# Modulation sums partly moved to the tensor engine, and a reworked drain and epilogue for the output projection

A Trainium2 kernel in Tile, reviewed for correctness before it was run.

## The reference

~~~python
import math
import jax, jax.numpy as jnp
from jax import lax
import numpy as np
D_MODEL = 1024
BATCH = 1
SEQ = 1024
DEPTH = 1
CHUNK = 64
Q_BLOCK = 128
SSM_WIDTH = 1024
SSM_GROUP = 16
SSM_GROUPS = SSM_WIDTH // SSM_GROUP
SSM_STATE = 64
DT_MIN = 1e-3
DT_MAX = 1e-1
MLA_HEADS = 16
QK_NOPE = 64
QK_ROPE = 32
V_HEAD = 64
Q_LORA = 256
KV_LORA = 256
MLA_WIDTH = MLA_HEADS * V_HEAD
ROPE_BASE = 10000.0
EPS = 1e-6
IN_SPLITS = (SSM_WIDTH, SSM_WIDTH, Q_LORA, KV_LORA, QK_ROPE, MLA_WIDTH, D_MODEL, D_MODEL)
IN_WIDTH = sum(IN_SPLITS)
kernel_name = "hybrid_s5_mla_gated_block"
def _rmsnorm(x, g):
    xf = x.astype(jnp.float32)
    y = xf * lax.rsqrt(jnp.mean(xf * xf, axis=-1, keepdims=True) + EPS)
    return (y * g.astype(jnp.float32)).astype(x.dtype)
def _cmul(ar, ai, br, bi):
    return ar * br - ai * bi, ar * bi + ai * br
def _ssm_branch(u, log_dt, a_re, a_im, b_re, b_im, c_re, c_im, d_skip):
    f32 = jnp.float32
    out_dtype = u.dtype
    bsz, seq, _ = u.shape
    n_chunks = seq // CHUNK
    u = u.astype(f32).reshape(bsz, n_chunks, CHUNK, SSM_GROUPS, SSM_GROUP)
    u = jnp.moveaxis(u, 1, 0)
    dt = jnp.exp(log_dt.astype(f32))[:, None]
    lr, li = a_re.astype(f32), a_im.astype(f32)
    mag = jnp.exp(lr * dt)
    abar_re, abar_im = mag * jnp.cos(li * dt), mag * jnp.sin(li * dt)
    den = lr * lr + li * li
    nr, ni = abar_re - 1.0, abar_im
    fr = (nr * lr + ni * li) / den
    fi = (ni * lr - nr * li) / den
    br, bi = b_re.astype(f32), b_im.astype(f32)
    bbar_re, bbar_im = _cmul(fr[..., None], fi[..., None], br, bi)
    cr_w, ci_w = c_re.astype(f32), c_im.astype(f32)
    d = d_skip.astype(f32).reshape(SSM_GROUPS, SSM_GROUP)
    def combine(e1, e2):
        a1r, a1i, b1r, b1i = e1
        a2r, a2i, b2r, b2i = e2
        ar, ai = _cmul(a2r, a2i, a1r, a1i)
        xr, xi = _cmul(a2r, a2i, b1r, b1i)
        return ar, ai, xr + b2r, xi + b2i
    def chunk_step(carry, u_c):
        sr, si = carry
        bur = jnp.einsum('btgp,gnp->btgn', u_c, bbar_re)
        bui = jnp.einsum('btgp,gnp->btgn', u_c, bbar_im)
        ar = jnp.broadcast_to(abar_re, bur.shape)
        ai = jnp.broadcast_to(abar_im, bur.shape)
        pr, pi_, xr, xi = lax.associative_scan(combine, (ar, ai, bur, bui), axis=1)
        cr, ci = _cmul(pr, pi_, sr[:, None], si[:, None])
        xr, xi = xr + cr, xi + ci
        y = (jnp.einsum('btgn,gpn->btgp', xr, cr_w)
             - jnp.einsum('btgn,gpn->btgp', xi, ci_w) + d * u_c)
        return (xr[:, -1], xi[:, -1]), y
    init = (jnp.zeros((bsz, SSM_GROUPS, SSM_STATE), f32),
            jnp.zeros((bsz, SSM_GROUPS, SSM_STATE), f32))
    _, ys = lax.scan(chunk_step, init, u)
    return jnp.moveaxis(ys, 0, 1).reshape(bsz, seq, SSM_WIDTH).astype(out_dtype)
def _rope(t, cos, sin):
    half = t.shape[-1] // 2
    t1, t2 = t[..., :half], t[..., half:]
    return jnp.concatenate([t1 * cos - t2 * sin, t2 * cos + t1 * sin], axis=-1).astype(t.dtype)
def _mla_branch(q_lat, kv_lat, k_rope, positions, g_q_norm, w_q_up, g_kv_norm, w_kv_up):
    bsz, seq, _ = q_lat.shape
    q = (_rmsnorm(q_lat, g_q_norm) @ w_q_up).reshape(bsz, seq, MLA_HEADS, QK_NOPE + QK_ROPE)
    q_nope, q_rope = q[..., :QK_NOPE], q[..., QK_NOPE:]
    kv = (_rmsnorm(kv_lat, g_kv_norm) @ w_kv_up).reshape(bsz, seq, MLA_HEADS, QK_NOPE + V_HEAD)
    k_nope, v = kv[..., :QK_NOPE], kv[..., QK_NOPE:]
    inv_freq = ROPE_BASE ** (-jnp.arange(0, QK_ROPE, 2, dtype=jnp.float32) / QK_ROPE)
    ang = positions.astype(jnp.float32)[..., None] * inv_freq
    cos, sin = jnp.cos(ang), jnp.sin(ang)
    q_rope = _rope(q_rope, cos[:, :, None], sin[:, :, None])
    k_rope = _rope(k_rope, cos, sin)
    n_blk = seq // Q_BLOCK
    key_chunk = jnp.arange(seq) // CHUNK
    scale = (QK_NOPE + QK_ROPE) ** -0.5
    def to_blocks(t):
        return jnp.moveaxis(t.reshape(bsz, n_blk, Q_BLOCK, *t.shape[2:]), 1, 0)
    def attend(args):
        qn, qr, blk = args
        s = (jnp.einsum('bqhd,bkhd->bhqk', qn, k_nope)
             + jnp.einsum('bqhr,bkr->bhqk', qr, k_rope)).astype(jnp.float32) * scale
        q_chunk = (blk * Q_BLOCK + jnp.arange(Q_BLOCK)) // CHUNK
        mask = key_chunk[None, :] <= q_chunk[:, None]
        p = jax.nn.softmax(jnp.where(mask, s, -jnp.inf), axis=-1).astype(v.dtype)
        return jnp.einsum('bhqk,bkhd->bqhd', p, v)
    o = lax.map(attend, (to_blocks(q_nope), to_blocks(q_rope), jnp.arange(n_blk)))
    return jnp.moveaxis(o, 0, 1).reshape(bsz, seq, MLA_WIDTH)
def setup_inputs(seed: int = 0) -> dict:
    key = jax.random.key(seed)
    ks = jax.random.split(key, 25)
    f32 = jnp.float32
    def nrm(k, shape, scale):
        return jax.random.normal(k, shape, f32) * scale
    positions = (jax.random.randint(ks[2], (BATCH, 1), 0, 2048, dtype=jnp.int32)
                 + jnp.arange(SEQ, dtype=jnp.int32)[None, :])
    return {
        "x": nrm(ks[0], (BATCH, SEQ, D_MODEL), 1.0),
        "c": nrm(ks[1], (BATCH, D_MODEL), 1.0),
        "positions": positions,
        "w_ada": nrm(ks[3], (DEPTH, D_MODEL, 3 * D_MODEL), 0.5 * D_MODEL ** -0.5),
        "b_ada": nrm(ks[4], (DEPTH, 3 * D_MODEL), 0.01),
        "g_pre": 1.0 + nrm(ks[5], (DEPTH, D_MODEL), 0.01),
        "w_in": nrm(ks[6], (DEPTH, D_MODEL, IN_WIDTH), D_MODEL ** -0.5),
        "ssm_log_dt": jax.random.uniform(ks[7], (DEPTH, SSM_GROUPS), f32,
                                         math.log(DT_MIN), math.log(DT_MAX)),
        "ssm_a_re": -0.5 + nrm(ks[8], (DEPTH, SSM_GROUPS, SSM_STATE), 0.01),
        "ssm_a_im": (jnp.pi * jnp.arange(SSM_STATE, dtype=f32)
                     + nrm(ks[9], (DEPTH, SSM_GROUPS, SSM_STATE), 0.01)),
        "ssm_b_re": nrm(ks[10], (DEPTH, SSM_GROUPS, SSM_STATE, SSM_GROUP), (2 * SSM_GROUP) ** -0.5),
        "ssm_b_im": nrm(ks[11], (DEPTH, SSM_GROUPS, SSM_STATE, SSM_GROUP), (2 * SSM_GROUP) ** -0.5),
        "ssm_c_re": nrm(ks[12], (DEPTH, SSM_GROUPS, SSM_GROUP, SSM_STATE), (2 * SSM_STATE) ** -0.5),
        "ssm_c_im": nrm(ks[13], (DEPTH, SSM_GROUPS, SSM_GROUP, SSM_STATE), (2 * SSM_STATE) ** -0.5),
        "ssm_d": nrm(ks[14], (DEPTH, SSM_WIDTH), 0.5),
        "w_glu": nrm(ks[15], (DEPTH, SSM_WIDTH, 2 * SSM_WIDTH), SSM_WIDTH ** -0.5),
        "b_glu": nrm(ks[16], (DEPTH, 2 * SSM_WIDTH), 0.01),
        "g_q_norm": 1.0 + nrm(ks[17], (DEPTH, Q_LORA), 0.01),
        "w_q_up": nrm(ks[18], (DEPTH, Q_LORA, MLA_HEADS * (QK_NOPE + QK_ROPE)), Q_LORA ** -0.5),
        "g_kv_norm": 1.0 + nrm(ks[19], (DEPTH, KV_LORA), 0.01),
        "w_kv_up": nrm(ks[20], (DEPTH, KV_LORA, MLA_HEADS * (QK_NOPE + V_HEAD)), KV_LORA ** -0.5),
        "w_br_ssm": nrm(ks[21], (DEPTH, SSM_WIDTH, D_MODEL), SSM_WIDTH ** -0.5),
        "w_br_mla": nrm(ks[22], (DEPTH, MLA_WIDTH, D_MODEL), MLA_WIDTH ** -0.5),
        "w_out": nrm(ks[23], (DEPTH, D_MODEL, D_MODEL), D_MODEL ** -0.5),
        "g_post": 1.0 + nrm(ks[24], (DEPTH, D_MODEL), 0.01),
    }
def reference(x, c, positions, w_ada, b_ada, g_pre, w_in, ssm_log_dt, ssm_a_re, ssm_a_im,
              ssm_b_re, ssm_b_im, ssm_c_re, ssm_c_im, ssm_d, w_glu, b_glu, g_q_norm, w_q_up,
              g_kv_norm, w_kv_up, w_br_ssm, w_br_mla, w_out, g_post):
    split_at = np.cumsum(IN_SPLITS)[:-1].tolist()
    for l in range(DEPTH):
        mod = c @ w_ada[l] + b_ada[l]
        shift, scale, gate = jnp.split(mod, 3, axis=-1)
        h = _rmsnorm(x, g_pre[l]) * (1.0 + scale[:, None]) + shift[:, None]
        proj = h @ w_in[l]
        u_s, z_s, q_lat, kv_lat, k_rope, z_m, gl_s, gl_m = jnp.split(proj, split_at, axis=-1)
        y_s = _ssm_branch(u_s, ssm_log_dt[l], ssm_a_re[l], ssm_a_im[l], ssm_b_re[l],
                          ssm_b_im[l], ssm_c_re[l], ssm_c_im[l], ssm_d[l])
        glu_a, glu_b = jnp.split(jax.nn.gelu(y_s) @ w_glu[l] + b_glu[l], 2, axis=-1)
        y_s = ((glu_a * jax.nn.sigmoid(glu_b)) * jax.nn.silu(z_s)) @ w_br_ssm[l]
        y_m = _mla_branch(q_lat, kv_lat, k_rope, positions, g_q_norm[l], w_q_up[l],
                          g_kv_norm[l], w_kv_up[l])
        y_m = (y_m * jax.nn.silu(z_m)) @ w_br_mla[l]
        merged = jax.nn.sigmoid(gl_s) * y_s + jax.nn.sigmoid(gl_m) * y_m
        out = merged @ w_out[l]
        x = x + gate[:, None] * _rmsnorm(out, g_post[l])
    return x
_drawn_inputs = setup_inputs
def setup_inputs(seed=0):
    import zlib
    import numpy as np
    out = dict(_drawn_inputs(seed))
    spreads = {}
    factors = {'b_ada': 4.171,
     'g_pre': 8.0,
     'ssm_a_re': 200.0,
     'b_glu': 61.463,
     'g_q_norm': 8.0,
     'g_kv_norm': 8.0,
     'g_post': 200.0,
     'ssm_log_dt': 35.232,
     'ssm_a_im': 33.888,
     'ssm_b_re': 47.064,
     'ssm_b_im': 46.704,
     'ssm_c_re': 46.984,
     'ssm_c_im': 46.96}
    for name, (base, spread) in spreads.items():
        noise = np.random.default_rng([zlib.crc32(name.encode()), seed]).standard_normal(out[name].shape)
        drawn = base * np.exp(spread * noise) if base else spread * noise
        out[name] = __import__('jax').numpy.asarray(drawn.astype(out[name].dtype))
    for name, factor in factors.items():
        out[name] = (out[name] * factor).astype(out[name].dtype)
    return out
~~~

## The kernel before

This version passed the check below.

Parts that the change does not touch are left out, as marked.

~~~python
import itertools
from contextlib import ExitStack
import numpy as np
import concourse.bass as bass
import concourse.tile as tile
from concourse import mybir
F32 = mybir.dt.float32
F32R = mybir.dt.float32r
I32 = mybir.dt.int32
AF = mybir.ActivationFunctionType
ALU = mybir.AluOpType
AX = mybir.AxisListType
PSUM = bass.MemoryType.PSUM
DRAM = bass.MemoryType.DRAM
S = 1024
D = 1024
KT = 8
G = 64
NS = 64
GP = 16
NB = 8
GB = 8
GH = 4
NH = 16
L = 8
PER_SLOT = (5, 5, 4) * 8
AHEAD = 2
LAG = 4
ASIDE = 3
W1, W2 = 2, 2
U_FIRST = 3
N_DEFER = 4
LATE_GATES = 2
HEADS = 16
EPS = 1e-6
SCALE = 96.0 ** -0.5
MAGIC = 12582912.0
BIG = 2.0 ** 100
# ... lines 39 to 42 left out
PI_LO = 3.1415925
HALF_PI = 1.5707963267948966
# ... lines 45 to 52 left out
TWO_PI = _two_pi_parts()
C_C, C_BADA, C_GPRE, C_BGLU, C_GQ, C_GKV = 0, 8, 32, 40, 56, 58
C_INVF = 60
N_COLS = 76
N_ROT = 32
NC = 128
def _body(ctx, tc, a, out):
    nc = tc.nc
    V, A, P, T = nc.vector, nc.scalar, nc.gpsimd, nc.tensor
    HALF = (slice(0, 512), slice(512, 1024))
    base = ctx.enter_context(tc.tile_pool(name="base", bufs=1))
    pools = {"raw": 3, "half": 4}
    h_ctx = ExitStack()
    evp = h_ctx.enter_context(tc.tile_pool(name="evp", bufs=5, side="right"))
    dram = ctx.enter_context(tc.tile_pool(name="dram", bufs=1, space=DRAM))
    ps_ctx = ExitStack()
    ps = ps_ctx.enter_context(tc.tile_pool(name="ps", bufs=3, space=PSUM))
    cols = base.tile([128, N_COLS], F32, name="cols")
    nc.sync.dma_start(out=cols, in_=a["cols"])
    ident = base.tile([128, 128], F32, name="ident")
    nc.sync.dma_start(out=ident, in_=a["ident"])
    ones = base.tile([128, 128], F32, name="ones")
    P.memset(ones, 1.0)
    half_pi = base.tile([128, 1], F32, name="half_pi")
    P.memset(half_pi, HALF_PI)
    zero1 = base.tile([128, 1], F32, name="zero1")
    P.memset(zero1, 0.0)
    def ev(name="ev"):
        return evp.tile([128, S], F32, tag="ev", name=name)
    def load_raw(src):
        raw = pools["w"].tile([128, KT, 128], F32, tag="wraw", name="wraw", bufs=pools["raw"])
# ... lines 84 to 87 left out
    def split_half(raw, eng=V):
        n = raw.shape[1]
        hi = pools["w"].tile([128, 4, 128], F32R, tag="whi", name="whi", bufs=pools["half"])[:, 0:n]
        lo = pools["w"].tile([128, 4, 128], F32R, tag="wlo", name="wlo", bufs=pools["half"])[:, 0:n]
# ... lines 92 to 101 left out
    def gemm(out_ps, whi, wlo, rhi, rlo, nk):
        for k in range(nk):
            for j, (w, r) in enumerate(((whi, rhi), (wlo, rhi), (whi, rlo))):
                for h in range(2):
                    c = slice(h * 512, h * 512 + 512)
                    T.matmul(out_ps[:, c], w[k], r[:, k, c],
                             start=(k == 0 and j == 0), stop=(k == nk - 1 and j == 2))
    def pair(pool, nk, name, **kw):
        hi = pool.tile([128, nk, S], F32R, name=name + "_hi", **kw)
        lo = pool.tile([128, nk, S], F32R, name=name + "_lo", **kw)
# ... lines 112 to 114 left out
    def rstd_steps(pool, ssq, n, name):
        w = ssq.shape[1]
        v = pool.tile([128, w], F32, tag="rs_v", name=name + "v", bufs=2)
        r = pool.tile([128, w], F32, tag="rs_r", name=name + "r", bufs=2)
        q = pool.tile([128, w], F32, tag="rs_q", name=name + "q", bufs=2)
# ... lines 120 to 129 left out
    def sbank(name):
        return ps.tile([128, 512], F32, tag="S", name=name, bufs=2)
    def token_sums(sq, name):
        t = sbank(name)
        for i in range(8):
            T.matmul(t[:, i:i + 1], sq[:, i * 128:i * 128 + 128], ones[:, 0:1], start=True, stop=True)
        return t[:, 0:8]
    def row_bcast(r, name):
# ... lines 138 to 140 left out
        t = ps.tile([128, S], F32, tag="A", name=name)
        for h in range(2):
            T.matmul(t[:, h * 512:h * 512 + 512], ones, dg[:, 4 * h:4 * h + 4, :], start=True, stop=True)
        return t
    def exact_exp(pool, dst, x, shape, name):
        k = pool.tile(shape, F32, tag="ee_k", name=name + "k")
        ki = pool.tile(shape, I32, tag="ee_i", name=name + "i")
        r = pool.tile(shape, F32, tag="ee_r", name=name + "r")
        p = pool.tile(shape, F32, tag="ee_p", name=name + "p")
        m = pool.tile(shape, F32, tag="ee_m", name=name + "m")
# ... lines 151 to 168 left out
    def reduce_angle(pool, r, shape, name):
        k = ev(name + "k") if pool is None else pool.tile(shape, F32, tag="ra_k", name=name + "k")
# ... lines 171 to 176 left out
    def sin_cos(pool, sin, cos, r, shape, name):
        ab = ev(name + "abs") if pool is None else pool.tile(shape, F32, tag="ra_k", name=name + "abs")
# ... lines 179 to 181 left out
    u_d = [dram.tile([L, 128, 128], F32, name=f"u_d{b}") for b in range(NB)]
    y_d = [dram.tile([L, 128, 128], F32, name=f"y_d{b}") for b in range(NB)]
    gate_d = {k: [dram.tile([128, S], F32, name=f"{k}_d{m}") for m in range(8)] for k in ("zs", "zm", "gs", "gm")}
    h_d = [dram.tile([128, S], F32, name=f"h_d{k}") for k in range(KT)]
    lat_d = [dram.tile([128, S], F32, name=f"lat_d{k}") for k in range(5)]
    pools["w"] = h_ctx.enter_context(tc.tile_pool(name="wp", bufs=2, side="right"))
    hp_ctx = ExitStack()
    hp = hp_ctx.enter_context(tc.tile_pool(name="hp", bufs=1, side="right"))
    h_hi = [hp.tile([128, S], F32R, name=f"h_hi{k}") for k in range(KT)]
    h_lo = [hp.tile([128, S], F32R, name=f"h_lo{k}") for k in range(KT)]
    sp_ctx = ExitStack()
    sp = sp_ctx.enter_context(tc.tile_pool(name="sp", bufs=1))
    x_ctx = ExitStack()
    xp = x_ctx.enter_context(tc.tile_pool(name="xp", bufs=1))
    xt = []
    ssq = xp.tile([128, 8], F32, name="ssq")
    for t in range(8):
        x_ = xp.tile([128, S], F32, name=f"xt{t}")
        nc.sync.dma_start(out=x_, in_=a["x"][t * 128:t * 128 + 128, :])
        xt.append(x_)
    macc = []
    def mod_quarter(n):
        m0 = xp.tile([128, 512], F32, name=f"m0{n}")
        for k in range(KT):
            wm = xp.tile([128, 512], F32, tag="wm", name="wm", bufs=8)
            wm_dma = nc.sync.dma_start(out=wm, in_=a["w_mod"][n, k])
            ck = cols[:, C_C + k:C_C + k + 1]
            if k == 0:
                V.tensor_scalar(m0, wm, ck, None, op0=ALU.mult)
            else:
                V.scalar_tensor_tensor(m0, wm, ck, m0, op0=ALU.mult, op1=ALU.add)
        macc.append(m0)
        return wm_dma
    for q in range(2):
        for t in range(4 * q, 4 * q + 4):
            sq = ev("sq")
            A.activation(sq, xt[t], AF.Square, accum_out=ssq[:, t:t + 1])
        rstd = rstd_of(xp, ssq[:, 4 * q:4 * q + 4], D, "x_")
        for t in range(4 * q, 4 * q + 4):
            r = rstd[:, t - 4 * q:t - 4 * q + 1]
# ... lines 222 to 232 left out
    gcol = base.tile([128, 8], F32, name="gcol")
    shift = base.tile([128, 8], F32, name="shift")
    gb = base.tile([128, 8], F32, name="gb")
    V.scalar_tensor_tensor(gb, cols[:, C_BADA + 8:C_BADA + 16], 1.0, cols[:, C_GPRE:C_GPRE + 8], op0=ALU.add, op1=ALU.mult)
    for n in range(4):
        mp = sbank("mp")
        for j in range(4):
            T.matmul(mp[:, j:j + 1], macc[n][:, j * 128:j * 128 + 128], ones[:, 0:1], start=True, stop=True)
        for j, k in enumerate(range(2 * n, 2 * n + 2)):
            A.activation(shift[:, k:k + 1], mp[:, j:j + 1], AF.Identity, bias=cols[:, C_BADA + k:C_BADA + k + 1])
            A.activation(gcol[:, k:k + 1], mp[:, 2 + j:3 + j], AF.Identity, bias=gb[:, k:k + 1],
                         scale=cols[:, C_GPRE + k:C_GPRE + k + 1])
        for k in range(2 * n, 2 * n + 2):
            hk = ev("hk")
            if n == 0:
                tp_ = ps.tile([128, S], F32, tag="A", name="xtp")
# ... lines 249 to 263 left out
    def gemm_h(out_ps, whi, wlo):
        order = []
        for k in range(KT):
            order += [(k, whi, h_hi), (k, wlo, h_hi)] + ([(k - 1, whi, h_lo)] if k else [])
        order.append((KT - 1, whi, h_lo))
        for n, (k, w, r) in enumerate(order):
            for h in range(2):
                c = slice(h * 512, h * 512 + 512)
                T.matmul(out_ps[:, c], w[k], r[k][:, c], start=(n == 0), stop=(n == len(order) - 1))
    def u_block(b):
        whi, wlo = first_w[b] if b < 2 else split_w(first_w[b]) if b == 2 else load_w(a["w_in"][b])
        up = ps.tile([128, S], F32, tag="A", name="up")
# ... lines 276 to 281 left out
    tp = x_ctx.enter_context(tc.tile_pool(name="tp", bufs=1))
    GN = [128, G]
    par = tp.tile([128, 3, G], F32, name="par")
# ... lines 285 to 289 left out
    dcol = sp.tile([128, NH + GP], F32, name="dcol")
    nc.sync.dma_start(out=dcol, in_=a["s_d"])
    lr, li = par[:, 1, :], par[:, 2, :]
    dt = tp.tile(GN, F32, name="dt")
    exact_exp(tp, dt, par[:, 0, :], GN, "dt")
    mag = tp.tile(GN, F32, name="mag")
    th = tp.tile(GN, F32, name="th")
# ... lines 297 to 300 left out
    sn = tp.tile(GN, F32, name="sn")
    cs = tp.tile(GN, F32, name="cs")
    sin_cos(tp, sn, cs, th, GN, "th")
    pr = tp.tile([128, 9, G], F32, name="pr")
    pi = tp.tile([128, 9, G], F32, name="pi")
    t1 = tp.tile([128, 8, G], F32, name="t1")
# ... lines 307 to 320 left out
    uc0, us0, uc1, us1 = (xp.tile([128, NH, 8, 2], F32, tag=f"xt{n}", name=f"rot{n}") for n in range(4))
    rho = sp.tile(GN, F32, name="rho")
# ... lines 323 to 339 left out
    for c_, s_ in ((uc0, us0), (uc1, us1)):
        P.memset(c_[:, :, 0], 1.0)
        P.memset(s_[:, :, 0], 0.0)
    for d_, x_ in ((uc0, cs), (us0, sn)):
        for q in range(2):
            r = slice(64 * q, 64 * q + 64)
            V.tensor_copy(d_[r, :, 1], x_[r].rearrange("n (b h g) -> n b h g", h=2, g=2)[:, :, q])
    unit(uc0[:, :, 1], us0[:, :, 1])
    def multiples(c, s, n):
# ... lines 349 to 358 left out
    fr = tp.tile(GN, F32, name="fr")
    fi = tp.tile(GN, F32, name="fi")
    den = tp.tile(GN, F32, name="den")
    nr = tp.tile(GN, F32, name="nr")
# ... lines 363 to 376 left out
    bb = tp.tile([128, G, GP], F32, name="bb")
    bs = tp.tile([128, G, GP], F32, name="bs")
# ... lines 379 to 387 left out
    ux = tp.tile([128, G, 9], F32, name="ux")
    vx = tp.tile([128, G, 9], F32, name="vx")
    wr = tp.tile([128, G, 8], F32, name="wr")
    wi = tp.tile([128, G, 8], F32, name="wi")
# ... lines 392 to 397 left out
    tab_d = dram.tile([128, NH, 328], F32, name="tab_d")
# ... lines 399 to 403 left out
    rot_d = dram.tile([NH, 128, N_ROT, 2], F32, name="rot_d")
    for i0, t in ((0, uc0), (8, us0), (16, uc1), (24, us1)):
        nc.sync.dma_start(out=rot_d[:, :, i0:i0 + 8, :].rearrange("b n i g -> n b (i g)"), in_=t.rearrange("n b i g -> n b (i g)"))
    def plain_tile(n):
        whi, wlo = load_w(a["w_in"][40 + n])
        lp = ps.tile([128, S], F32, tag="A", name="lp")
# ... lines 410 to 462 left out
    def gate_pair(p):
# ... lines 464 to 477 left out
        def left(n):
            if n == 0:
                t["a"], t["b"] = load_raw(a["w_in"][8 + 2 * p]), load_raw(a["w_in"][9 + 2 * p])
                t["s"] = xp2.tile([128, KT, 128], F32, tag="sx", name="sx")
# ... lines 482 to 491 left out
        def product(n, w):
            if n % 2 == 0:
                t["p"] = ps.tile([128, S], F32, tag="A", name="gp_")
# ... lines 495 to 519 left out
    DEFER = range(16 - N_DEFER, 16)
    part_d = {p: dram.tile([128, 3, 512], F32, name=f"part_d{p}") for p in DEFER}
    def early_products(p):
        t = {}
        def left(n):
            if n == 0:
                t["a"], t["b"] = load_raw(a["w_in"][8 + 2 * p]), load_raw(a["w_in"][9 + 2 * p])
                t["s"] = xp2.tile([128, KT, 128], F32, tag="sx", name="sx")
# ... lines 528 to 534 left out
        def product(n, w):
            t[n] = ps.tile([128, S], F32, tag="A", name="gp_")[:, 0:512]
# ... lines 537 to 544 left out
    def late_products(p):
# ... lines 546 to 557 left out
        def product(n, w):
            if n % 2 == 0:
                t["p"] = ps.tile([128, S], F32, tag="A", name="gp_")
            t[n] = t["p"][:, HALF[n % 2]]
            quad_product(t[n], w, (0, 1, 3, 5)[n])
        def after(n):
            h0, h1 = HALF
            if n == 0:
                t["e"], t["f"], t["g"] = (x_ops["late"].tile([128, S], F32, tag="d", name="d", bufs=5) for _ in range(3))
# ... lines 567 to 619 left out
    rope_d = [dram.tile([128, S], F32, name=f"rope_d{n}") for n in range(2)]
    pos = tp.tile([128, 8], I32, name="pos")
    nc.sync.dma_start(out=pos, in_=a["pos"])
    posf = tp.tile([128, 8], F32, name="posf")
    V.tensor_copy(posf, pos)
    RS = [128, 8, 16]
    ang = tp.tile(RS, F32, name="ang")
# ... lines 627 to 629 left out
    trig = [tp.tile(RS, F32, name=f"trig{n}") for n in range(2)]
    sin_cos(tp, trig[0], trig[1], ang, RS, "rope")
    for n in range(2):
        e = ev("rtab")
        ef = e.rearrange("q (t d f) -> q t d f", t=8, f=16)
        RB = [128, 8, 4, 16]
# ... lines 636 to 649 left out
    xp2 = x2_ctx.enter_context(tc.tile_pool(name="xp2", bufs=1, side="right"))
    for n in (2, 4, 6):
        x_ops[n] = [xp2.tile([128, 4, 512], F32R, name=f"x_{m}{n}") for m in ("hi", "lo")]
    bp_ctx = ExitStack()
    bp = bp_ctx.enter_context(tc.tile_pool(name="bp", bufs=1))
    tt = [bp.tile([128, GH, 128], F32, name=f"tt{i}") for i in range(2)]
    kt_d = [dram.tile([128, 2 * 128], F32, name=f"kt_d{i}") for i in range(2)]
    kt = bp.tile([128, 16, GP], F32, name="kt")
    P.memset(kt[:, 0:8], 0.0)
    rhos = bp.tile([128, GH, NC], F32, name="rhos")
    P.memset(rhos[:, :, 0], 0.0)
    zs = [bp.tile([128, GH, NC], F32, name=f"z{i}") for i in range(3)]
    for t in zs:
        P.memset(t[:, :, 0], 0.0)
    pk = bp.tile([128, 2, 2, NC], F32, name="pk")
    P.memset(pk[..., 0], 0.0)
    def table(c, parts):
        n = sum(parts) * GH
        t = bp.tile([128, n], F32, tag=f"tab{c}", name="tab", bufs=1)
# ... lines 669 to 673 left out
    def ssm_win(hb):
        t, (bb_, bs_, wr_, wi_) = table(0, (GP, GP, 8, 8))
        nc.sync.dma_start(out=t, in_=tab_d[:, hb, 0:192])
        wt = bp.tile([128, GH, 8, GP], F32, tag="wt", name="wt")
        tm = bp.tile([128, GH, 9, GP], F32, tag="rt", name="tm", bufs=2)
# ... lines 679 to 682 left out
        win = bp.tile([128, GH, 128], F32, tag="win", name="win")
# ... lines 684 to 688 left out
    def ssm_taps(hb):
# ... lines 690 to 692 left out
        cx = bp.tile([128, GH, GP], F32, tag="cx", name="cx", bufs=1)
        cy = bp.tile([128, GH, GP], F32, tag="cy", name="cy", bufs=1)
        nc.sync.dma_start(out=cx, in_=a["s_cx"][:, g, :])
        nc.sync.dma_start(out=cy, in_=a["s_cy"][:, g, :])
        ca = bp.tile([128, GH, 9, GP], F32, tag="ca", name="ca", bufs=2)
        tm = bp.tile([128, GH, 9, GP], F32, tag="rt", name="tm", bufs=2)
# ... lines 699 to 715 left out
    def ssm_load(b):
        us = []
        for q in range(2):
            u = bp.tile([128, GH, 128], F32, tag="u", name="u", bufs=3)
# ... lines 720 to 722 left out
    def ssm_turns(hb):
        r = bp.tile([128, N_ROT, 2], F32, tag="rot", name="rot_", bufs=2)
        nc.sync.dma_start(out=r, in_=rot_d[hb])
        w = bp.tile([128, GH, 9, GP], F32, tag="rt", name="w", bufs=2).rearrange("n g j p -> n (g j p)")
# ... lines 727 to 740 left out
        cs = bp.tile([128, 2, GH, NC], F32, tag="cs", name="cs")
# ... lines 742 to 746 left out
    def ssm_states(hb, win, u, turns):
# ... lines 748 to 753 left out
        def crossed(x, y):
            t = bp.tile([128, GH, 9, GP], F32, tag="rt", name="t", bufs=2).rearrange("n g j p -> n (g j p)")
# ... lines 756 to 809 left out
    stp = ctx.enter_context(tc.tile_pool(name="stp", bufs=1))
    st = stp.tile([128, KT, S], F32R, tag="st", name="lat")
    lp_ctx = ExitStack()
    lt = lp_ctx.enter_context(tc.tile_pool(name="lt", bufs=1))
    r_sin = lt.tile([128, S], F32, name="r_sin")
    r_cos = lt.tile([128, S], F32, name="r_cos")
    nc.sync.dma_start(out=r_sin, in_=rope_d[0])
    nc.sync.dma_start(out=r_cos, in_=rope_d[1])
    SWAP = [(i + 16) % 32 for i in range(32)]
    rq_d = [dram.tile([2, 128, S], F32, name=f"rq_d{g}") for g in range(5)]
# ... lines 820 to 844 left out
    wt_d = [dram.tile([128, 4, 512], F32, name=f"wt_d{j}") for j in range(7)]
    wt_d[0], wt_d[1], wt_d[5] = w_q[:, 0:4, 0:512], w_q[:, 4:8, 0:512], w_q[:, 4:8, 512:1024]
    gw_d = dram.tile([128, S], F32, name="gw_d")
# ... lines 848 to 854 left out
    for g in range(4):
        raw = pools["w"].tile([128, KT, 128], F32, tag="wraw", name="uraw", bufs=pools["raw"])[:, 0:2]
        nc.sync.dma_start(out=raw, in_=a["w_qr"][g])
        hi, lo = split_w(raw)
        p_ = ps.tile([128, S], F32, tag="A", name="qr_")
# ... lines 860 to 868 left out
    x_ops["late"] = hp_ctx.enter_context(tc.tile_pool(name="dp", bufs=1, side="right"))
    credit[0] = 0
    units[0] = run_steps([(late_products(p), 4) for p in DEFER])
    NOPE = (0, 64, 0, 64)
    ROPE = (64, 0, 96, 32)
    EXTRA = (96, 32, 64, 0)
    NV = 3
    rs_d = dram.tile([HEADS, S], F32, name="rs_d")
    rr_d = dram.tile([HEADS, S], F32, name="rr_d")
    o_d = [dram.tile([128, S], F32, name=f"o_d{p}") for p in range(8)]
    k_hi, k_lo, q_hi, q_lo, v_hi, v_lo = [], [], [], [], [], []
    def qk_tiles(pool, types, aug):
        for t in types:
            for lst, nm in ((k_hi, "k_hi"), (k_lo, "k_lo"), (q_hi, "q_hi"), (q_lo, "q_lo")):
                lst.append(pool.tile([128, S], F32R, name=f"{nm}{t}"))
# ... lines 884 to 896 left out
    kq = kq_ctx.enter_context(tc.tile_pool(name="kq", bufs=1))
    qk_tiles(kq, (0, 1), lambda: ev("aug"))
    def load_up(src, n):
        raw = kq.tile([128, 2, n], F32, tag="uraw", name="uraw", bufs=2)
        nc.sync.dma_start(out=raw, in_=src)
        hi = kq.tile([128, 2, n], F32R, tag="uhi", name="uhi")
        lo = kq.tile([128, 2, n], F32R, tag="ulo", name="ulo")
# ... lines 904 to 909 left out
    def gemm_half(nhi, nlo, hi, lo, c, name):
# ... lines 911 to 914 left out
        return p_
    def nope_pair(src, nhi, nlo, dhi, dlo, t0):
        hi, lo = load_up(src, 128)
        for c in HALF:
# ... lines 919 to 946 left out
    MAXP = [((0, 256),), ((0, 256),), ((0, 384),), ((0, 512),), ((0, 384), (384, 256)), ((0, 512), (512, 256)),
            ((0, 512), (512, 384)), ((0, 512), (512, 512))]
    def row_max(h):
        t = h % 4
        x0 = EXTRA[t]
        mx = base.tile([128, 8], F32, tag="mx", name="mx", bufs=2)
        my = base.tile([128, 4], F32, tag="my", name="my", bufs=2)
# ... lines 954 to 963 left out
    def row_max_out(h):
# ... lines 965 to 969 left out
        mr = base.tile([8, 128], F32R, tag="mr", name="mr", bufs=2)
# ... lines 971 to 974 left out
    def scores(h, kt, half):
# ... lines 976 to 984 left out
        p32 = ap_.tile([128, 512], F32, tag="p32", name="p32", bufs=2)
        phi = ap_.tile([128, 512], F32R, tag="phi", name="phi", bufs=5)
        plo = ap_.tile([128, 512], F32R, tag="plo", name="plo", bufs=5)
# ... lines 988 to 997 left out
    STEPS = [(kt, half) for kt in range(8) for half in range(2) if half or kt < 4]
    outs, pend = {}, []
    def product(h, kt, half, phi, plo, qs, w):
        sl, vs = (h // 2) % NV, slice(64, 192) if h % 2 else slice(0, 128)
        if h not in outs:
            outs[h] = ([pa.tile([128, 512], F32, tag=f"O{n}", name=f"o_ps{n}", bufs=1) for n in range(2)],
                       ap_.tile([128, S], F32, tag="oe", name="oe", bufs=2))
# ... lines 1005 to 1062 left out
    set_a = ctx.enter_context(tc.tile_pool(name="set_a", bufs=1, side="right"))
    ap_ = at_ctx.enter_context(tc.tile_pool(name="ap", bufs=2, side="right"))
    vp_ = [(at_ctx if n else v0_ctx).enter_context(tc.tile_pool(name=f"vp{n}", bufs=1, side="right")) for n in (2, 1, 0)][::-1]
    pa = at_ctx.enter_context(tc.tile_pool(name="pa", bufs=6, space=PSUM))
    apools["bank"] = lambda name: pa.tile([128, 512], F32, tag="A", name=name)
    v_hi += [None] * NV
    v_lo += [None] * NV
    for n, t in ((0, 2), (0, 0), (2, 1)):
        v_hi[t] = vp_[n].tile([128, 8, 192], F32R, name=f"v_hi{t}")
        v_lo[t] = vp_[n].tile([128, 8, 192], F32R, name=f"v_lo{t}")
# ... lines 1073 to 1075 left out
    for n, t in ((1, 2), (2, 3)):
        qk_tiles(vp_[n], (t,), lambda: ap_.tile([128, S], F32, tag="oe", name="aug", bufs=2))
    LEFT_AHEAD, LATE = 2, (0, 4, 1, 2, 3, 5, 6)
    WHEN = (7, 8, 9, 10, 11), (1, 2, 4, 5, 7, 8, 9, 11), (1, 2, 5, 6, 8, 9, 10, 11)
    QUADS = ((0, 0), (1, 1), (0, 1), (1, 0))
    K2 = (slice(0, 2), slice(2, 4))
    def vt(name):
        return lp["v"].tile([128, 512], F32, tag="v", name=name, bufs=7)
    def slot(j, name):
        return tuple(lp[j].tile([128, 4, 512], F32R, tag=f"{n}{j}", name=f"{name}_{n}{j}", bufs=1) for n in ("hi", "lo"))
# ... lines 1086 to 1103 left out
    class Stage(Built):
# ... lines 1105 to 1114 left out
        def sums2(self):
            for ks in self.ks:
                t = vt("T2").unsqueeze(1) if self.width == 1 else lp["s"].tile([128, 2, 512], F32, tag="side", name="T2", bufs=2)
# ... lines 1118 to 1120 left out
        def sums(self):
            self.spill = [dram.tile([128, 4, 512], F32, name=f"{self.name}_t{n}") for n in (1, 2, 4)]
            side = lambda: lp["s"].tile([128, 2, 512], F32, tag="side", name="T", bufs=2)
# ... lines 1124 to 1151 left out
        def from2(self, d, x):
            for ks, t in zip(self.ks, self.t2):
                P.tensor_tensor(self.q[d][:, ks, :], self.q[x][:, ks, :], t, op=ALU.subtract)
        def source(self, j, done=False):
            if done:
                if j < 2 and self.spill:
# ... lines 1158 to 1165 left out
    def left_operands(late, a1, a2, b1, b2):
        s1 = lp["w"].tile([128, 4, 128], F32, tag="S1", name="S1", bufs=1)
        s2 = lp["w"].tile([128, 4, 128], F32, tag="S2", name="S2", bufs=1)
# ... lines 1169 to 1175 left out
        def make(j):
            hi = lp["w"].tile([128, 4, 128], F32R, tag="whi", name="whi", bufs=3)
            lo = lp["w"].tile([128, 4, 128], F32R, tag="wlo", name="wlo", bufs=3)
# ... lines 1179 to 1187 left out
    class Pair:
        def __init__(self, quads, set_, epi, load=True, after=None, other=None, end=None, queue=nc.sync,
                     barrier=False, order=range(7)):
            self.quads, self.set, self.epi, self.ahead = quads, set_, epi, load
            self.after, self.other, self.end, self.queue = after, other, end, queue
            self.raw, self.left, self.barrier, self.order = None, [], barrier, order
        def load(self):
            if self.raw is None and self.ahead:
                self.raw = []
                for src in self.quads:
                    t = lp["w"].tile([128, KT, 128], F32, tag="raw", name="raw", bufs=4)
                    self.queue.dma_start(out=t, in_=src)
                    self.raw += [t[:, 0:4, :], t[:, 4:8, :]]
        def make_left(self):
            if not self.left:
                self.load()
                self.make = left_operands(self.barrier, *(self.raw if self.ahead else self.quads))
            hi, lo, rest = self.make(self.order[len(self.left)])
            self.left.append((hi, lo))
            return rest
    def add_into(p_, t):
        u = lp["s"].tile([128, 512], F32, tag="s", name="u", bufs=3)
        V.tensor_tensor(u, p_, t, op=ALU.add)
        return u
    def run_pairs(pairs):
        stages, epis, done = [], {}, []
        def finish(epi, quad, p_, t):
            r = epi(quad, p_, t)
            if r is not None:
                stages.append(r)
        def results(epi, j, ps, u):
            if j == 4 and 2 not in u:
                return
            if j == 0:
                u[1] = lp["s"].tile([128, 512], F32, tag="s", name="u", bufs=3)
                A.activation(u[1], ps[0], AF.Copy)
            elif j == 1:
                finish(epi, (0, 0), ps[1], u[1])
            elif j == 2:
                u[2] = add_into(ps[2], u[1])
                if 4 in ps:
                    u[3] = add_into(ps[4], u[2])
            elif j == 3:
                u[4] = add_into(ps[3], u[2])
                if 3 in u:
                    finish(epi, (1, 1), ps[3], u[3])
            elif j == 4:
                u[3] = add_into(ps[4], u[2])
                finish(epi, (1, 1), ps[3], u[3])
            elif j == 5:
                finish(epi, (0, 1), ps[5], u[4])
            else:
                finish(epi, (1, 0), ps[6], u[3])
        def flush():
            for n in range(2):
                while stages:
                    for _ in stages.pop(0):
                        pass
                if done:
                    results(*done.pop())
        for n, p in enumerate(pairs):
            if n + 1 < len(pairs):
                pairs[n + 1].load()
            if p.barrier:
                flush()
            epi = epis.pop(n) if n in epis else p.epi()
            ps, u = {}, {}
            for j in range(7):
                rests = []
                for q in range(j, j + LEFT_AHEAD + 1):
                    p2 = pairs[n + q // 7] if n + q // 7 < len(pairs) else None
                    if p2 is p or p2 is not None and (q % 7 < 2 or not p2.barrier):
                        while len(p2.left) <= q % 7:
                            rests.append(p2.make_left())
                p.set.steps(7 + j)
                for r in rests:
                    r()
                if p.after is not None:
                    p.after.steps(j)
                for r in list(stages):
                    if next(r, stages) is stages:
                        stages.remove(r)
                if done:
                    results(*done.pop())
                if j == 6 and n + 1 < len(pairs) and not pairs[n + 1].barrier:
                    epis[n + 1] = pairs[n + 1].epi()
                (lhi, llo), (rhi, rlo) = p.left[j], p.set.ops[j]
                p_ = lp["ps"].tile([128, 512], F32, tag="A", name="sw")
                for k in range(4):
                    for i, (l, r) in enumerate(((lhi, rhi), (llo, rhi), (lhi, rlo))):
                        T.matmul(p_, l[:, k, :], r[:, k, :], start=(k == 0 and i == 0), stop=(k == 3 and i == 2))
                ps[p.order[j]] = p_
                done.append((epi, p.order[j], ps, u))
                if p.other is not None:
                    next(p.other, None)
            if p.end is not None:
                p.end()
        flush()
    def load_y():
        for k in range(KT):
            nc.sync.dma_start(out=st32[:, k, :].rearrange("q (j c) -> q j c", j=L), in_=y_d[k].rearrange("j q c -> q j c"))
        yield
    def open_set():
        v0_ctx.close()
        lp["v"] = ctx.enter_context(tc.tile_pool(name="hv", bufs=1))
        lp[2] = ctx.enter_context(tc.tile_pool(name="set2", bufs=1))
        yield from ge.sums2()
        ge.source(0, True)
        yield
    def w_out_sums():
        q = {}
        for n, (r, c) in enumerate(((0, 1), (0, 0), (1, 1), (1, 0))):
            q[r, c] = set_a.tile([128, 4, 512], F32, tag=("hi0", "lo0", "hi1", "lo1")[n], name="wq")
            with tc.issue_after(lp["row"].ins):
                nc.sync.dma_start(out=q[r, c], in_=w_q[:, 4 * r:4 * r + 4, c * 512:c * 512 + 512])
        yield
# ... lines 1304 to 1310 left out
    def gate_row():
        t = set_a.tile([128, 2, S], F32, tag="hi0", name="gacc")[:, 0]
        for k in range(0, KT, 2):
            w = set_a.tile([128, 2, S], F32, tag="hi1", name="wg")
# ... lines 1315 to 1322 left out
        w = set_a.tile([128, 2, S], F32, tag="hi1", name="gr")
# ... lines 1324 to 1326 left out
        for h in range(2):
            gps = bank("gps")
            T.matmul(gps, ones, t[:, HALF[h]], start=True, stop=True)
            V.tensor_tensor(t[:, HALF[h]], gps, w[:, 0, HALF[h]], op=ALU.add)
        yield
        V.tensor_tensor(t, t, w[:, 1], op=ALU.mult)
        nc.sync.dma_start(out=gw_d, in_=t)
        yield
    def first_left(n):
        for i in range(n):
            with tc.issue_after(lp["exp"].ins):
                if i == 2:
                    next(ge.build)
                first.make_left()()
            yield
    lp[0] = lp[1] = set_a
    aside = chain(w_out_sums(), gate_row())
    for h in range(HEADS):
# ... lines 1345 to 1347 left out
        if t == 0:
            fills.append(prep_pair(g, 1))
        elif g < 3:
            fills.append((iter((None,) * 3), prep_pair(g + 1, 0), values(g + 1))[t - 1])
        if 2 <= h < 12:
# ... lines 1353 to 1356 left out
        if h == 13:
            st32 = stp.tile([128, KT, S], F32, tag="st", name="st")
# ... lines 1359 to 1362 left out
        if h == 14:
            kq_ctx.close()
            lp["w"] = ctx.enter_context(tc.tile_pool(name="wp4", bufs=1))
# ... lines 1366 to 1372 left out
        weave(attend(h), chain(*fills), 9, n)
    while pend:
        product(*pend.pop(0))
    at_ctx.close()
    hv = lp["s"] = ctx.enter_context(tc.tile_pool(name="hv2", bufs=1))
    set_b = ctx.enter_context(tc.tile_pool(name="set_b", bufs=1))
    for j in range(3, 7):
        lp[j] = set_b
    lp["ps"] = ctx.enter_context(tc.tile_pool(name="pf", bufs=8, space=PSUM))
    def gated_heads():
        rsum = hv.tile([128, HEADS, 8], F32, name="rsum", bufs=1)
        def load(k):
            nc.sync.dma_start(out=st32[:, k, :], in_=o_d[k])
            z = hv.tile([128, S], F32, tag="side", name="zml", bufs=2)
# ... lines 1387 to 1393 left out
        for k in range(KT):
            yield
            V.tensor_tensor(st32[:, k, :], st32[:, k, :], z, op=ALU.mult)
            r = hv.tile([128, S], F32, tag="side", name="rbl", bufs=2)
            for b in range(2):
                nc.sync.dma_start(out=r[64 * b:64 * b + 64, :], in_=rr_d[2 * k + b:2 * k + b + 1, :].partition_broadcast(64))
            if k + 1 < KT:
                z = load(k + 1)
            yield
            P.tensor_tensor(st32[:, k, :], st32[:, k, :], r, op=ALU.mult)
    ys_d = [dram.tile([128, S], F32, name=f"ys_d{m}") for m in range(8)]
    m1_d = [dram.tile([128, S], F32, name=f"m1_d{m}") for m in range(8)]
    side = gated_heads()
    def glu_epi(m):
# ... lines 1408 to 1411 left out
        def epi(quad, p_, s_):
# ... lines 1413 to 1420 left out
            return stage(h) if h in a_ and h in g_ else None
        def stage(h):
            e = P if m == 7 else V
            e.tensor_tensor(g_[h], g_[h], z_[h], op=ALU.mult)
            e.tensor_tensor(a_[h], a_[h], g_[h], op=ALU.mult)
            yield
            nc.sync.dma_start(out=ys_d[m][:, HALF[h]], in_=a_[h])
        return epi
    def slow(gen):
        for n, _ in enumerate(gen):
            yield
            if n % 2:
# ... lines 1433 to 1437 left out
    def load_stage(src, first, n):
        for k in range(first, KT, n):
            for i in range(k, min(k + n, KT)):
                nc.sync.dma_start(out=st32[:, i, :], in_=src[i])
            yield
    def gate_loads(key, m):
        g_ = {}
        def load(n):
            if n < 4:
                row, h = QUADS[n]
                g_[n] = vt("gl")
                nc.sync.dma_start(out=g_[n], in_=gate_d[key][m + row][:, HALF[h]])
        def take(quad):
            n = QUADS.index(quad)
# ... lines 1452 to 1456 left out
    def bm_epi(m):
        gates_ = gate_loads("gm", m)
        def epi(quad, p_, s_):
            row, h = quad
            g = gates_(quad)
            c = vt("bmc")
            V.tensor_tensor(c, p_, s_, op=ALU.add)
            return stage(m + row, h, g, c)
        def stage(k, h, g, c):
            P.tensor_tensor(g, g, c, op=ALU.mult)
            yield
            nc.sync.dma_start(out=m1_d[k][:, HALF[h]], in_=g)
            yield
        return epi
    later = []
    def add_later(eng):
        while later:
            k, h, g = later.pop(0)
            d = st32[:, k, :].rearrange("q (c j) -> q j c", j=L)[:, 4 * h:4 * h + 4]
            eng.tensor_tensor(d, d, g.rearrange("q (j c) -> q j c", j=4), op=ALU.add)
    def bs_epi(m):
        gates_ = gate_loads("gs", m)
        def epi(quad, p_, s_):
            row, h = quad
            g = gates_(quad)
            c = vt("bsc")
            V.tensor_tensor(c, p_, s_, op=ALU.add)
            V.tensor_tensor(g, g, c, op=ALU.mult)
            later.append((m + row, h, g))
            if m == 6:
                add_later(V)
            return stage() if m > 0 else None
        def stage():
            add_later(P)
            yield
# ... lines 1492 to 1496 left out
    class Loaded(Built):
        def __init__(self):
            self.when = list(WHEN[2])
            self.ops, self.raw = [], {}
            self.build = split_steps("wo", self.ops, self.source, (V, P, V, V, P, V, V))
        def load(self, j):
            for ks in K2 if j < 7 else ():
                if j == 1:
                    t = hv.tile([128, 2, 512], F32, tag="side", name="wof", bufs=2)
                else:
                    t = lp["w"].tile([128, 2, 512], F32, tag="raw", name="wof", bufs=4)
                nc.sync.dma_start(out=t, in_=wt_d[LATE[j]][:, ks, :])
                self.raw.setdefault(j, []).append((ks, t))
        def source(self, j, done=False):
            if done:
                if j > 1:
                    self.load(j + 2)
            return self.raw[j]
    wo = Loaded()
    for m in range(0, 8, 2):
        pairs.append(Pair((a["w_bs"][m], a["w_bs"][m + 1]), ys, lambda m=m: bs_epi(m), after=wo if m == 6 else None,
                          other={2: load_stage(m1_d, 0, 2), 4: map(wo.load, (1, 7, 7, 7, 7, 0)), 6: map(wo.load, (7, 7, 7, 7, 2, 3))}.get(m)))
    rows = []
    def out_epi(t0):
        if not rows:
            rows.append(hv.tile([128, S], F32, tag="side", name="gw", bufs=2))
            nc.sync.dma_start(out=rows[0], in_=gw_d)
        o_, x_ = {}, {}
        def load_x():
            for n in range(2):
                x_[n] = lp["w"].tile([128, S], F32, tag="raw", name="xr", bufs=4)
                nc.sync.dma_start(out=x_[n], in_=a["x"][(t0 + n) * 128:(t0 + n) * 128 + 128, :])
        if t0:
            load_x()
        def epi(quad, p_, s_):
            row, h = quad
            if quad == (1, 1) and not t0:
                load_x()
            c = vt("oc")
            V.tensor_tensor(c, p_, s_, op=ALU.add)
            return stage(row, h, c)
        def stage(row, h, c):
            q = hv.tile([128, 1], F32, tag="ossq", name="ossq", bufs=8)
            sq = hv.tile([128, 512], F32, tag="s", name="osq", bufs=3)
            A.activation(sq, c, AF.Square, accum_out=q)
            o_[row, h] = c, q
            if (row, 1 - h) not in o_:
                return
            if t0 < 6:
                yield
            (c0, q0), (c1, q1) = o_[row, 0], o_[row, 1]
            V.tensor_tensor(q0, q0, q1, op=ALU.add)
            rest = rstd_steps(hv, q0, D, "o_")
            yield
            r = rest()
            for n, c in enumerate((c0, c1)):
                V.scalar_tensor_tensor(c, c, r, rows[0][:, HALF[n]], op0=ALU.mult, op1=ALU.mult)
                e = V if t0 == 6 and row and n else P
                e.tensor_tensor(c, x_[row][:, HALF[n]], c, op=ALU.add)
                nc.sync.dma_start(out=out[(t0 + row) * 128:(t0 + row) * 128 + 128, HALF[n]], in_=c)
# ... lines 1557 to 1566 left out
def _layout(i):
# ... lines 1568 to 1577 left out
    w_cols = np.concatenate([wi[:, o[0]:o[1]][:, perm], wi[:, o[1]:o[2]], wi[:, o[5]:o[6]], wi[:, o[6]:o[7]],
                             wi[:, o[7]:o[8]], wi[:, o[2]:o[4]], np.tile(kr, (1, 4))], axis=1)
# ... lines 1580 to 1611 left out
    r["extra"] = np.ascontiguousarray(np.tile(ex.reshape(2, 32, S), (1, 4, 1)))
# ... lines 1613 to 1621 left out
def kernel(**inputs):
# ... lines 1623 to 1626 left out
    aps = {n: nc.dram_tensor("in_" + n, v.shape, mybir.dt.from_np(v.dtype), kind="ExternalInput").ap()
           for n, v in arrays.items()}
    out = nc.dram_tensor("out_0", (S, D), F32, kind="ExternalOutput").ap()
    with tile.TileContext(nc, schedule_with_timeline_sim=True) as tc, ExitStack() as ctx:
        _body(ctx, tc, aps, out)
    r = _run(nc, [{"in_" + n: v for n, v in arrays.items()}], core_ids=[0])
    return r.results[0]["out_0"].reshape(1, S, D)
~~~

## The change

The change shortens the two ends of the kernel. At the start, the last three of eight modulation weight blocks per quarter go straight to the tensor engine as accumulating matmuls against the columns of c, which takes that work off the vector engine. At the end, squares are written over the spent PSUM product and the post-norm gain is multiplied in before rstd is known, so each half row finishes with one fused multiply-add. In the last pair the gained half rows get tiles of their own, so the gain does not wait for the square, and the two remaining rows advance alternately in the final drain.

~~~diff
--- before.py
+++ after.py
@@ -30,8 +30,9 @@
 W1, W2 = 2, 2
 U_FIRST = 3
 N_DEFER = 4
 LATE_GATES = 2
+M_PE = 3
 HEADS = 16
 EPS = 1e-6
 SCALE = 96.0 ** -0.5
 MAGIC = 12582912.0
@@ -201,17 +202,20 @@
         xt.append(x_)
     macc = []
     def mod_quarter(n):
         m0 = xp.tile([128, 512], F32, name=f"m0{n}")
+        terms = [(m0, ones[:, 0:1])]
         for k in range(KT):
             wm = xp.tile([128, 512], F32, tag="wm", name="wm", bufs=8)
             wm_dma = nc.sync.dma_start(out=wm, in_=a["w_mod"][n, k])
             ck = cols[:, C_C + k:C_C + k + 1]
-            if k == 0:
+            if k >= KT - M_PE:
+                terms.append((wm, ck))
+            elif k == 0:
                 V.tensor_scalar(m0, wm, ck, None, op0=ALU.mult)
             else:
                 V.scalar_tensor_tensor(m0, wm, ck, m0, op0=ALU.mult, op1=ALU.add)
-        macc.append(m0)
+        macc.append(terms)
         return wm_dma
     for q in range(2):
         for t in range(4 * q, 4 * q + 4):
             sq = ev("sq")
@@ -236,9 +240,10 @@
     V.scalar_tensor_tensor(gb, cols[:, C_BADA + 8:C_BADA + 16], 1.0, cols[:, C_GPRE:C_GPRE + 8], op0=ALU.add, op1=ALU.mult)
     for n in range(4):
         mp = sbank("mp")
         for j in range(4):
-            T.matmul(mp[:, j:j + 1], macc[n][:, j * 128:j * 128 + 128], ones[:, 0:1], start=True, stop=True)
+            for i, (w, c) in enumerate(macc[n]):
+                T.matmul(mp[:, j:j + 1], w[:, j * 128:j * 128 + 128], c, start=(i == 0), stop=(i == len(macc[n]) - 1))
         for j, k in enumerate(range(2 * n, 2 * n + 2)):
             A.activation(shift[:, k:k + 1], mp[:, j:j + 1], AF.Identity, bias=cols[:, C_BADA + k:C_BADA + k + 1])
             A.activation(gcol[:, k:k + 1], mp[:, 2 + j:3 + j], AF.Identity, bias=gb[:, k:k + 1],
                          scale=cols[:, C_GPRE + k:C_GPRE + k + 1])
@@ -1281,9 +1286,14 @@
                 if p.other is not None:
                     next(p.other, None)
             if p.end is not None:
                 p.end()
-        flush()
+        while done:
+            results(*done.pop())
+        while stages:
+            for r in list(stages):
+                if next(r, stages) is stages:
+                    stages.remove(r)
     def load_y():
         for k in range(KT):
             nc.sync.dma_start(out=st32[:, k, :].rearrange("q (j c) -> q j c", j=L), in_=y_d[k].rearrange("j q c -> q j c"))
         yield
@@ -1533,28 +1543,28 @@
             if quad == (1, 1) and not t0:
                 load_x()
             c = vt("oc")
             V.tensor_tensor(c, p_, s_, op=ALU.add)
-            return stage(row, h, c)
-        def stage(row, h, c):
+            return stage(row, h, c, p_)
+        def stage(row, h, c, p_):
             q = hv.tile([128, 1], F32, tag="ossq", name="ossq", bufs=8)
-            sq = hv.tile([128, 512], F32, tag="s", name="osq", bufs=3)
-            A.activation(sq, c, AF.Square, accum_out=q)
-            o_[row, h] = c, q
+            A.activation(p_, c, AF.Square, accum_out=q)
+            g = hv.tile([128, 512], F32, tag="s", name="og", bufs=3) if t0 == 6 else c
+            e = V if t0 == 6 and row else P
+            e.tensor_tensor(g, c, rows[0][:, HALF[h]], op=ALU.mult)
+            o_[row, h] = g, q
             if (row, 1 - h) not in o_:
                 return
             if t0 < 6:
                 yield
-            (c0, q0), (c1, q1) = o_[row, 0], o_[row, 1]
+            (g0, q0), (g1, q1) = o_[row, 0], o_[row, 1]
             V.tensor_tensor(q0, q0, q1, op=ALU.add)
             rest = rstd_steps(hv, q0, D, "o_")
             yield
             r = rest()
-            for n, c in enumerate((c0, c1)):
-                V.scalar_tensor_tensor(c, c, r, rows[0][:, HALF[n]], op0=ALU.mult, op1=ALU.mult)
-                e = V if t0 == 6 and row and n else P
-                e.tensor_tensor(c, x_[row][:, HALF[n]], c, op=ALU.add)
-                nc.sync.dma_start(out=out[(t0 + row) * 128:(t0 + row) * 128 + 128, HALF[n]], in_=c)
+            for n, g in enumerate((g0, g1)):
+                V.scalar_tensor_tensor(g, g, r, x_[row][:, HALF[n]], op0=ALU.mult, op1=ALU.add)
+                nc.sync.dma_start(out=out[(t0 + row) * 128:(t0 + row) * 128 + 128, HALF[n]], in_=g)
         return epi
     for t in range(0, 8, 2):
         ta, tb = slice(t * 128, t * 128 + 128), slice(t * 128 + 128, t * 128 + 256)
         pairs.append(Pair((st32[:, 0:4, ta], st32[:, 4:8, ta], st32[:, 0:4, tb], st32[:, 4:8, tb]), wo, lambda t=t: out_epi(t),
~~~

## The check

The check is the build for the chip, then a run in the instruction-level simulator with its race detector on. The run must end, and the outputs must be finite and agree with the reference within bounds. The ways it can end:

A. it passes
B. a data race: two accesses to the same memory (SBUF, PSUM or DRAM) that nothing orders, a PSUM bank conflict among them
C. a semaphore race: a wait that different increments can meet, or an increment or clear that is not ordered with a wait and can change what the wait sees
D. deadlock or hang: instructions wait on each other for ever, whether the build finds the cycle, the simulator stops, or the run times out
E. NaN or inf turns up in an output or on the way
F. wrong values: finite, but they differ from the reference by more than the check allows
G. a read of memory that was never written or still holds another tile's data, or an access out of bounds
H. the build refuses the kernel: no space, an operand or instruction that the hardware rules do not allow, or a check of the builder such as low-precision accumulation
I. the chip stops the program with an error

## The review, before the run

**Modulation, slots of `wm` (8).** Blocks k = 5..7 of each quarter now live until the `mp` matmuls.
- After quarters 0 and 1, six slots are held. Quarter 2 streams k = 0..4 through the other two, then k = 5 and 6 keep them.
- Its k = 7 waits for quarter 0's matmuls. Those need only quarter 0's `m0`, its `wm` tiles, the base tiles `ones` and `cols` and a bank of tag `S`, so they are ready work. Quarter 3 waits on quarter 1 in the same way. Tight, but no cycle in the lines shown.

**Modulation, PSUM and values.** The four column groups share one bank, and each `start` clears that bank's written-bits (the Trainium skill, "PSUM — Partial Sum Buffer"). Each group closes before the next opens, because `i` is the inner loop, and same-bank accesses within a tile stay in order. `wm_k.T @ c_k` equals the old multiply followed by the sum over `ones`. Operands stay fp32. Safe.

**Square into `p_`.** ScalarE writes fp32 to PSUM, which is allowed. `p_` has already been read by `V.tensor_tensor(c, p_, s_, ...)`. For product 3, the `u[4]` addition also reads `p_`, and tile dependencies order the overwrite after it. Safe.

**Numerics of the epilogue.** `(c*gw)*r + x` is the old expression reassociated. The square is taken from `c`, and the in-place gain for `t0 < 6` is ordered after it. Safe.

**Final drain.** At most one entry remains in `done`, and its stage is appended before the round-robin. Two `rstd_steps` can now be open at once, and `rs_v`, `rs_r` and `rs_q` have two slots each. Safe.

**Tag `s` in `hv`, three slots: the least trusted place.** `lp["s"]` is `hv`, so `og` shares these slots with every `u` (`tag="s", name="u", bufs=3`). The old `osq` was scratch and was free as soon as the square ended. For `t0 == 6`, `og` lives until its row is written out.

`wo` is loaded by `LATE`, so the product order should be 0, 4, 1, 2, 3, 5, 6. A result is handled one trip after its matmul, and a stage first runs one trip after that. First writes in tag `s` for the last pair are:
1. `u1`, from product 0.
2. `og(0,0)`, when the stage of product 1's result runs, ahead of the next results.
3. `u2` = ps2 + `u1`. All three slots are now taken, and `u1` is then released.
4. `u3` = ps4 + `u2`, in the slot of `u1`.
5. `u4` = ps3 + `u2`, which needs a fourth slot.

At step 5 the holders are:
- `og(0,0)`: released only after row 0's output, which needs the sum of squares of `c(0,1)` = ps5 + `u4`.
- `u2`: released only after `u4` has read it.
- `u3`: released only after `c(1,1)` and `c(1,0)` = ps6 + `u3`.

`c(1,0)` does not read `u4`, so reordering might seem a way out. But it is a `vt("oc")` tile of tag `v`, and its first write comes after that of `c(0,1)` in the same tag. `c(0,1)` needs `u4`. Every way to free a slot therefore passes through `u4`, which is a cycle.

The default order 0..6 gives the same result. `og(0,0)`, `u2` and `u4` hold the slots and `u3` has none. `c(1,1)` needs `u3` and precedes `c(0,1)`, the only reader that would free `u4`.

The old code fits exactly three: at `u4` the live tiles are `u2`, `u3` and `u4`. The final round-robin cannot help, since the shortage arises in the middle of the last pair. Pairs with `t0 < 6` set `g = c`, and their epilogue takes nothing from `s`.

The slot allocator should find this cycle while building, before any instruction runs.

Chances: A 9, B 2, C 1, D 82, E 1, F 2, G 1, H 2, I 0.
Forecast: D.

## The result

The version deadlocked.

~~~text
DeadlockException: Deadlock detected!
Tile u_13592 (needed by I-13593, InstTensorTensor from kernel.py::1215) is waiting for a slot of tag 's' of pool 'hv2' (bufs=3); all of that tag's slots are held by og_13573, u_13575, u_13577.
If the tiles on a line above must be live at the same time, raise bufs= for their tag or give some of them another tag.
  line 1640, in kernel: with tile.TileContext(nc, schedule_with_timeline_sim=True) as tc, ExitStack() as ctx:
~~~

## The repair

A later version passed the same check. Against the failing version:

~~~diff
--- before.py
+++ after.py
@@ -1525,36 +1525,40 @@
     wo = Loaded()
     for m in range(0, 8, 2):
         pairs.append(Pair((a["w_bs"][m], a["w_bs"][m + 1]), ys, lambda m=m: bs_epi(m), after=wo if m == 6 else None,
                           other={2: load_stage(m1_d, 0, 2), 4: map(wo.load, (1, 7, 7, 7, 7, 0)), 6: map(wo.load, (7, 7, 7, 7, 2, 3))}.get(m)))
     rows = []
     def out_epi(t0):
         if not rows:
             rows.append(hv.tile([128, S], F32, tag="side", name="gw", bufs=2))
             nc.sync.dma_start(out=rows[0], in_=gw_d)
-        o_, x_ = {}, {}
+        o_, x_, g_ = {}, {}, {}
         def load_x():
             for n in range(2):
                 x_[n] = lp["w"].tile([128, S], F32, tag="raw", name="xr", bufs=4)
                 nc.sync.dma_start(out=x_[n], in_=a["x"][(t0 + n) * 128:(t0 + n) * 128 + 128, :])
         if t0:
             load_x()
         def epi(quad, p_, s_):
             row, h = quad
             if quad == (1, 1) and not t0:
                 load_x()
             c = vt("oc")
             V.tensor_tensor(c, p_, s_, op=ALU.add)
             return stage(row, h, c, p_)
         def stage(row, h, c, p_):
             q = hv.tile([128, 1], F32, tag="ossq", name="ossq", bufs=8)
             A.activation(p_, c, AF.Square, accum_out=q)
-            g = hv.tile([128, 512], F32, tag="s", name="og", bufs=3) if t0 == 6 else c
+            g = c
+            if t0 == 6:
+                if row not in g_:
+                    g_[row] = lp["w"].tile([128, S], F32, tag="raw", name="og", bufs=4)
+                g = g_[row][:, HALF[h]]
             e = V if t0 == 6 and row else P
             e.tensor_tensor(g, c, rows[0][:, HALF[h]], op=ALU.mult)
             o_[row, h] = g, q
             if (row, 1 - h) not in o_:
                 return
             if t0 < 6:
                 yield
             (g0, q0), (g1, q1) = o_[row, 0], o_[row, 1]
             V.tensor_tensor(q0, q0, q1, op=ALU.add)
~~~

## Which parts matter

Each of these was run through the same check:

- only the part of the repair at lines 1534 to 1534 (from `o_, x_ = {}, {}`) of the failing version: deadlocked, as before

## Why

**The fault.** The change makes a long-lived tile in a tag sized for short-lived ones: `g = hv.tile([128, 512], F32, tag="s", name="og", bufs=3) if t0 == 6 else c`. `lp["s"]` is `hv`, so `og` shares three slots with every `u` of `run_pairs`. The old `osq` sat in the same tag, but only the square wrote it and nothing read it. `og` lives until its row is scaled and sent out.

**Placing the message.** `og` exists only for `t0 == 6`, the last pair.

- Two `u` tiles two numbers apart, 13575 and 13577, fit one branch: `u[2] = add_into(ps[2], u[1])`, then `if 4 in ps: u[3] = add_into(ps[4], u[2])`. So product 4 came before product 2, as `LATE` has it. The holders are `u[2]` and `u[3]`.
- `og_13573` stands just before them. Stages run ahead of `results` in a trip, and the stage of quad (0, 0), appended after product 1, runs in the trip that handles product 2. So this is `og` of row 0, half 0.
- If the add into `u[3]` is 13578, then 13579 to 13591 is thirteen numbers: one `sw` tile and 4 × 3 matmuls. After them comes `u_13592`, made by an `add_into`: `u[4] = add_into(ps[3], u[2])`.

**The cycle.** In code order the holders are `og(0,0)`, `u[2]` and `u[3]`, and the waiter `u[4]` comes after all three. None of them can be freed before `u[4]` is written.

- `u[2]` is still to be read by the add that writes `u[4]`.
- `og(0,0)` needs row 0's sum of squares. That needs `c(0,1)`, which is `ps[5]` plus `u[4]`.
- `u[3]` is last read by `c(1,0)`. That tile is in tag `v`, where its first write comes after that of `c(0,1)`, which needs `u[4]`.

Before the change, the live tiles at this point were `u[2]`, `u[3]` and `u[4]`. They fill three slots exactly.

**The repair.** The curing line is `g_[row] = lp["w"].tile([128, S], F32, tag="raw", name="og", bufs=4)`, together with `g = g_[row][:, HALF[h]]`. `og` leaves tag `s`, so in the lines shown its three slots serve only the `u` tiles of `run_pairs`. Each row now has one tile of full width.

The two `og` tiles take slots in `raw` beside the two `xr` tiles of the last pair, four in all. They must wait until the previous pair's `xr` tiles are released. Those are read only by that pair's outputs, which hold nothing in tag `s` because `g` is `c` there. The wait ends, so this is a cure and does not just silence the check.

The added `g_` in `o_, x_, g_ = {}, {}, {}` is only the dictionary for the new tiles. Run alone, it deadlocked as before. The tile lines without it were not run, and they read `g_`, so they need it.

The modulation matmuls, the square into `p_` and the new final drain are untouched by the repair and are in the version that passed. They do not cause the fault.

**Not settled.** By count, a fourth slot for tag `s` would also do: after `u[4]`, `u[2]` frees its slot for the next `og`, and so on. Whether the pool has the space is not shown, and this was not run.

## On a chip

Only the builder objects: the tool raises the exception while the TileContext is closing, so no program results that a chip could run. This rests on the tool message and the code; nothing shown says what hardware would do.

## The review in hindsight

The review was right. The deciding step was to list the first writes in tag `s` for the last pair and count holders at "`u4` = ps3 + `u2`, which needs a fourth slot". The tool names holders of just those kinds, an `og` and two `u` tiles, and as the waiter a `u` written by an InstTensorTensor; in the lines shown only `add_into` writes a `u` that way.

It also closed the one apparent way out. `c(1,0)` does not read `u4`, but its tile follows `c(0,1)` in tag `v`, so it cannot be written first.

The product order was inferred from `LATE`, since the line that would set it is cut short. The numbers of the two `u` holders, two apart, fit the inference: product 4 came before product 2. Its side remark that the default order deadlocks too was not run.

## What to carry to other kernels

When a scratch tile is replaced by one that later code reads, recount its tag: list every tile of the tag in order of first write, with the last reader of each, and find the point where most are live. A tile that is freed only at the end of a row counts against every temporary of its tag that is live between its first write and that end. Check also whether an apparent way out is closed by the write order within another tag. One cure is to move the long-lived tile to a tag in which enough slots are released by work that does not depend on it; that tag must then be recounted in the same way.
